# A change to a kernel

A Trainium2 kernel in raw Bass. Each change is traced through the code before it is run; then its result is given, and at the end why.

## The inputs

From the reference program:

~~~python
D_MODEL = 2048
BATCH = 1
SEQ = 256
DEPTH = 1
CHUNK = 64
N_MIXERS = 3
HEAD_DIM = 64
ROPE_THETA = 10000.0
MAX_START_FRAME = 4096
RMS_EPS = 1e-6
SUBLN_EPS = 1e-5
MASK_VALUE = -1e30
SWA_WINDOW = 128
SWA_WINDOW_CHUNKS = SWA_WINDOW // CHUNK
SWA_Q_HEADS = D_MODEL // HEAD_DIM
SWA_KV_HEADS = 8
SWA_GROUP = SWA_Q_HEADS // SWA_KV_HEADS
DIFF_HEADS = D_MODEL // (2 * HEAD_DIM)
DIFF_Q_BLOCK = 128
RWKV_HEAD = 64
RWKV_HEADS = D_MODEL // RWKV_HEAD
RWKV_DECAY_LORA = 96
RWKV_AAA_LORA = 96
RWKV_GATE_LORA = 256
RWKV_LNX_EPS = 64e-5
FFN_HIDDEN = ((8 * D_MODEL // 3 + 255) // 256) * 256
N_SWA_LAYERS = (DEPTH + N_MIXERS - 1) // N_MIXERS
N_DIFF_LAYERS = (DEPTH + N_MIXERS - 2) // N_MIXERS
N_RWKV_LAYERS = DEPTH // N_MIXERS
kernel_name = "hybrid_swa_diff_rwkv7_adaln_sandwich"
~~~

The reference program's inputs, by name, type and shape:

~~~text
x: float32 [1, 256, 2048]
c: float32 [1, 2048]
positions: int32 [1, 256]
mod_w: float32 [1, 2048, 12288]
mod_b: float32 [1, 12288]
norm_g: float32 [1, 4, 2048]
ffn_w_in: float32 [1, 2048, 11264]
ffn_w_out: float32 [1, 5632, 2048]
swa_w_qkv: float32 [1, 2048, 3072]
swa_w_o: float32 [1, 2048, 2048]
swa_sinks: float32 [1, 32]
diff_w_qkv: float32 [0, 2048, 6144]
diff_w_o: float32 [0, 2048, 2048]
diff_lambda: float32 [0, 4, 64]
diff_subln_g: float32 [0, 128]
rwkv_mu: float32 [0, 6, 2048]
rwkv_w_rkv: float32 [0, 3, 2048, 2048]
rwkv_w_o: float32 [0, 2048, 2048]
rwkv_w0: float32 [0, 2048]
rwkv_w1: float32 [0, 2048, 96]
rwkv_w2: float32 [0, 96, 2048]
rwkv_a0: float32 [0, 2048]
rwkv_a1: float32 [0, 2048, 96]
rwkv_a2: float32 [0, 96, 2048]
rwkv_g1: float32 [0, 2048, 256]
rwkv_g2: float32 [0, 256, 2048]
rwkv_k_k: float32 [0, 2048]
rwkv_k_a: float32 [0, 2048]
rwkv_r_k: float32 [0, 32, 64]
rwkv_lnx_g: float32 [0, 2048]
rwkv_lnx_b: float32 [0, 2048]
~~~

## The kernel

This version passes the check below. Parts that the changes do not touch are left out, as marked.

~~~python
from contextlib import ExitStack
import concourse.bass as bass
from concourse import mybir
P = 128
F32 = mybir.dt.float32
F32R = mybir.dt.float32r
I32 = mybir.dt.int32
ACT = mybir.ActivationFunctionType
ALU = mybir.AluOpType
AX = mybir.AxisListType
D = 2048
T = 256
HB = T // P
KT = D // P
N = 512
NB = D // N
HD = 64
HALF = HD // 2
CHUNK = 64
QH = D // HD
KVH = 8
KVW = KVH * HD
# ... lines 23 to 25 left out
SCALE = float(HD) ** -0.5
# ... lines 27 to 31 left out
MHALF = D // 2
# ... lines 33 to 39 left out
PI_IN = 3.1415925
TWO_PI = (6.28125, 0.0019350051879882812, 3.0199188e-07)
ROUND = 12582912.0
def after(q, s, n=1):
    return q + (s + n) // 4, (s + n) % 4
def build(nc, x, crow, cT, mod_h, pos, invf, mod_w, modbT, gT, w_qkv, w_o, sinks, w_in, w_out, out):
    with ExitStack() as ctx:
        def sb(name, shape, dt=F32):
            return ctx.enter_context(nc.sbuf_tensor(name, shape, dt))
        def sem(name):
            return ctx.enter_context(nc.semaphore(name))
# ... lines 51 to 54 left out
        cb = sb("cb", [P, D])
# ... lines 56 to 59 left out
        gcol = sb("gcol", [P, 4, KT])
        mbias = sb("mbias", [P, 6 * KT])
# ... lines 62 to 64 left out
        ropeC = sb("ropeC", [P, HB, HD])
        ropeS = sb("ropeS", [P, HB, HD])
        mask = sb("mask", [P, 3 * CHUNK])
        sinkp = sb("sinkp", [P, 2 * QH])
        sinkn = sb("sinkn", [P, 2 * QH])
# ... lines 70 to 73 left out
        kst = sb("kst", [P, HB, 2, 2, HD])
        vst = sb("vst", [P, HB, 2, HD])
# ... lines 76 to 78 left out
        den = sb("den", [P, 2, HB, 4])
# ... lines 80 to 84 left out
        nT = at("nT", 48, [P, KT, T])
        posi = at("posi", 72, [P, HB], I32)
        posf = at("posf", 73, [P, HB])
        freq = at("freq", 74, [P, HALF])
# ... lines 89 to 95 left out
        qs = at("qs", 32, [P, HB, N])
# ... lines 97 to 100 left out
        s0 = at("s0", 50, [P, 2, 4, P])
        s1 = at("s1", 54, [P, 2, 4, 2 * P])
        pT = at("pT", 62, [P, 2, 3, 4, P])
        vr = at("vr", 74, [P, HB, KVW])
        rtmp = at("rtmp", 62, [P, HB, N])
# ... lines 106 to 108 left out
        diag1 = at("diag1", 72, [P, 8, P])
        junk = at("junk", 76, [P, N])
        hf = at("hf", 76, [P, 2, 4 * P])
        guT = at("guT", 0, [P, FT, T])
        diag3 = at("diag3", 44, [P, 8, P])
        sg = at("sg", 72, [P, HB, N])
        gu = at("gu", 76, [P, HB, N])
        ps = ctx.enter_context(nc.psum_tensor("ps", [P, 8, N], F32))
        def gated(b, e):
            k = 16 + 2 * (NB * b + e)
            return guT[:, k:k + 2].rearrange("p k t -> p (k t)")
        w_loaded = [sem(f"w_loaded{s}") for s in range(WRING)]
        hi_done, lo_done = sem("hi_done"), sem("lo_done")
        pe_done = sem("pe_done")
        m_loaded = [sem(f"m_loaded{s}") for s in range(MRING)]
        g_loaded = [sem(f"g_loaded{s}") for s in range(GRING)]
# ... lines 125 to 131 stand in the diff
        silu_c = sem("silu_c")
        setup = sem("setup")
        sines = sem("sines")
        tables = sem("tables")
        xsq, xms, xrs, xn, xt, nT_done = (sem(n) for n in ("xsq", "xms", "xrs", "xn", "xt", "nT_done"))
        a1, hf_done, hhi_done, h_ready = (sem(n) for n in ("a1", "hf_done", "hhi_done", "h_ready"))
        half_done, half_evac = sem("half_done"), sem("half_evac")
        rope_a, rope_b, rope_c = sem("rope_a"), sem("rope_b"), sem("rope_c")
        zeros, k_staged, v_staged = sem("zeros"), sem("k_staged"), sem("v_staged")
# ... lines 141 to 148 stand in the diff
        ysq, ychain, yms, yrs, z_done = sem("ysq"), sem("ychain"), sem("yms"), sem("yrs"), sem("z_done")
        x1_done, x1sq, n2_act, n2_dve, n2_pe = (sem(n) for n in ("x1_done", "x1sq", "n2_act", "n2_dve", "n2_pe"))
        hf2, hhi2, h2_ready, h2p_ready, a2 = (sem(n) for n in ("hf2", "hhi2", "h2_ready", "h2p_ready", "a2"))
        f_half, silu_done, gu_done, gu_pe, guT_done = (
            sem(n) for n in ("f_half", "silu_done", "gu_done", "gu_pe", "guT_done"))
        gk_hi, gk_lo = sem("gk_hi"), sem("gk_lo")
        y2_bank, y2sq, y2sum, y2ms, y2rs, y2_step, y2_pool, stored = (
            sem(n) for n in ("y2_bank", "y2sq", "y2sum", "y2ms", "y2rs", "y2_step", "y2_pool", "stored"))
        def piece_of(j):
            return 2 * (j // 4) + j % 2, j // 2 % 2
        block = ctx.enter_context(nc.Block())
        @block.sync
        def _(sp):
            def load_w(q, s, src, first=False):
                if not first:
                    for done in (hi_done, lo_done):
                        sp.wait_ge(done, 4 * q + s - 3)
                sp.dma_start(raw[:, s], src).then_inc(w_loaded[s], 16)
# ... lines 167 to 171 left out
            def load_m(n, j):
# ... lines 173 to 177 left out
                src = mod_w[bass.ds(4 * (n - 8) + f, 1), :, half * MHALF:(half + 1) * MHALF]
                sp.dma_start(mraw[:, j % 4], src.rearrange("a p k -> p (a k)")).then_inc(m_loaded[j % 4], 16)
# ... lines 180 to 187 left out
            sp.dma_start(cb[:, :], crow).then_inc(cb_in, 16)
# ... lines 189 to 203 left out
            def beside(i, w, cols, n, last=False):
# ... lines 205 to 211 left out
                if last:
# ... lines 213 to 218 left out
            beside(6, (w_o, w_o), (0, 1), 15, last=True)
# ... lines 220 to 247 left out
            with sp.Fori(0, FT // 4) as i:
                for s in range(4):
                    src = w_out.rearrange("(k s p) (a n) -> s p k a n", p=P, s=4, n=N)[s][:, bass.ds(i, 1)]
                    load_w(G_F2 // 4 + i, s, src)
            for b in range(HB):
                for e in range(NB):
                    if e < POOL_ADDS[b]:
                        sp.wait_ge(y2_pool, POOL_ADDS[0] * b + e + 1)
                    else:
                        sp.wait_ge(y2_step, 5 * b + NB + e - POOL_ADDS[b] + 1)
                    cs = slice(e * N, (e + 1) * N)
                    sp.dma_start(out[b * P:(b + 1) * P, cs], x1[:, b, cs]).then_inc(stored, 16)
            sp.wait_ge(stored, 16 * NB * HB)
        @block.scalar
        def _(act):
            A = nc.scalar.activation
            def hi(q, s):
                act.wait_ge(w_loaded[s], 16 * (q + 1))
                if not (isinstance(q, int) and 4 * q + s < SRING):
                    act.wait_ge(pe_done, 4 * q + s - 1)
# ... lines 268 to 274 stand in the diff
            A(ccz[:, :, 0], ccol[:, :], ACT.Silu).then_inc(silu_c, 1)
            act.wait_ge(x_in, 32)
            for b in range(HB):
                A(nT[:, 8 * b:8 * b + 8].rearrange("p k t -> p (k t)"), x0[:, b], ACT.Square,
                  accum_out=ssq[:, b, 0:1]).then_inc(xsq, 1)
# ... lines 280 to 307 stand in the diff
                for g in range(3 * c, 3 * c + 3):
                    hi(g // 4, g % 4)
# ... lines 310 to 315 stand in the diff
                    if e == 2 and b == 0:
                        act.wait_ge(rope_c, 1)
                    A(dst[:, b], ps[:, 2 * e + b], ACT.Copy).then_inc(half_evac, 1)
                if e == 0:
                    hi(3, 0)
            def probs(i, u, between=None):
                act.wait_ge(m_ready, 2 * i + u + 1)
                for b in range(HB):
                    for h in range(4):
                        s = s0[:, u, h] if b == 0 else s1[:, u, h, CHUNK:]
                        p = A(s, s, ACT.Exp, bias=negm[:, u, b, h:h + 1], scale=SCALE,
                              accum_out=den[:, u, b, h:h + 1])
                    if b == 0 and between is not None:
                        between()
                p.then_inc(p_exp, 1)
# ... lines 331 to 342 stand in the diff
                        act.wait_ge(pt_pe, 6 * i + 3 * u + part + 1)
                        A(pT[:, u, part].rearrange("p h t -> p (h t)"), ps[:, 3 + 2 * u + part if part else 2 + u],
                          ACT.Copy).then_inc(pt_act, 1)
            def oT_out(i):
                for u in range(2):
                    act.wait_ge(pv_pe, 2 * i + u + 1)
                    A(oThi[:, bass.ds(4 * i + 2 * u, 2)].rearrange("p a t -> p (a t)"), ps[:, 6 + u],
                      ACT.Copy).then_inc(oThi_done, 1)
            def attention(i, first, last):
                q = 3 + i
                hi(*after(q, 0))
                if not first:
                    normalise(i - 1)
                hi(*after(q, 1))
                if not first:
# ... lines 358 to 360 left out
                for e in range(2):
                    act.wait_ge(qk_pe, 3 * i + e + 1)
                    A(qT[:, 2 * e:2 * e + 2].rearrange("p a t -> p (a t)"), ps[:, 2 + e],
                      ACT.Copy).then_inc(qT_done, 1)
                act.wait_ge(qk_pe, 3 * i + 3)
                A(kT[:].rearrange("p u t -> p (u t)"), ps[:, 4], ACT.Copy).then_inc(kT_done, 1)
                if not first:
                    oT_out(i - 1)
                if last:
# ... lines 370 to 373 left out
                def evac_q(b):
                    if b == 0:
                        act.wait_ge(rope_c, i + 2)
                    half_ready(half_done, i + 4, q, b)
                    A(qs[:, b], ps[:, b], ACT.Copy).then_inc(half_evac, 1)
# ... lines 379 to 381 left out
            def evac_y(w):
                for b in range(HB):
                    half_ready(half_done, 7 + w, 6 + w, b)
                    yb = y[:, b, bass.ds(w * N, N)]
                    A(yb, ps[:, b], ACT.Copy).then_inc(half_evac, 1)
                    act.wait_ge(half_evac, 12 + 2 * w + b + 1)
                    if not (isinstance(w, int) and w == b == 0):
                        act.wait_ge(ysq, 2 * w + b)
                    A(junk[:, :], yb, ACT.Square, accum_out=ssq[:, b, bass.ds(w, 1)]).then_inc(ysq, 1)
# ... lines 391 to 394 left out
            normalise(3)
# ... lines 396 to 398 left out
            def grow_evac(rnd, b0, n0):
                for e in range(2):
                    act.wait_ge(diag_pe, n0 + 2 * rnd + e + 1)
                    A(grow[:, bass.ds((2 * rnd + e) * N, N)], ps[:, b0 + e],
                      ACT.Copy).then_inc(grow_done, 1)
# ... lines 404 to 411 left out
            def squares_y3(b):
                half_ready(half_done, 10, 9, b)
                A(y[:, b, 3 * N:], ps[:, b], ACT.Square, accum_out=ssq[:, b, 3:4]).then_inc(ysq, 1)
            def squares_x1(b):
                for e in range(4):
                    cs = slice(e * N, (e + 1) * N)
                    act.wait_ge(x1_done, 4 * b + e + 1)
                    A(y[:, b, cs], x1[:, b, cs], ACT.Square, accum_out=ssq[:, b, e:e + 1]).then_inc(x1sq, 1)
            def h2_hi(*steps):
                for n in steps:
                    b, r = H2_STEPS[n]
                    act.wait_ge(hf2, n + 1)
                    A(hThi[:, 4 * r:4 * r + 4, b * P:(b + 1) * P],
                      hf[:, n % 2].rearrange("p (k t) -> p k t", t=P), ACT.Copy).then_inc(hhi2, 1)
# ... lines 426 to 433 left out
            A(y[:, 1, 0:D // 2], x1[:, 1, 0:D // 2], ACT.Copy, scale=rstd[:, 3:4]).then_inc(n2_act, 1)
# ... lines 435 to 437 left out
            def f1(i, first, tail):
                q = 10 + 2 * i
                for u in range(2):
                    for s in range(4):
# ... lines 442 to 445 left out
                        if u == 0 and s == 1 and not first:
                            act.wait_ge(gu_pe, 2 * i - 1)
                            A(guT[:, bass.ds(4 * i - 4, 4), 0:P],
                              ps[:, 6].rearrange("p (k t) -> p k t", t=P), ACT.Copy).then_inc(guT_done, 1)
                        if u == 0 and s == 3:
                            if not first:
                                act.wait_ge(gu_done, 2 * i)
                            for b in range(HB):
                                half_ready(f_half, 2 * i + 1, q, b)
                                A(sg[:, b], ps[:, b], ACT.Silu).then_inc(silu_done, 1)
                        if tail and u == 1 and s in (0, 2):
                            grow_evac(s // 2, 4, 4)
            def gk(i, s):
                act.wait_ge(pe_done, G_F2 + 4 * i + s - 3)
                if isinstance(i, int) and i == 0 and s == 0:
                    act.wait_ge(guT_done, 2 * (FB - 1))
                A(hThi[:, s], guT[:, bass.ds(4 * i + s, 1)].rearrange("p k t -> p (k t)"),
                  ACT.Copy).then_inc(gk_hi, 1)
# ... lines 464 to 468 left out
            A(guT[:, 4 * FB - 4:4 * FB, 0:P], ps[:, 6].rearrange("p (k t) -> p k t", t=P),
              ACT.Copy).then_inc(guT_done, 1)
# ... lines 471 to 484 left out
            for n in range(HB * NB):
                act.wait_ge(y2_bank, n + 1)
                A(guT[:, 2 * n:2 * n + 2].rearrange("p k t -> p (k t)"), ps[:, n], ACT.Square,
                  accum_out=ssq[:, n // NB, n % NB:n % NB + 1]).then_inc(y2sq, 1)
        @block.vector
        def _(dve):
# ... lines 491 to 495 left out
            def mod(n, j):
                f, half = piece_of(j)
                done = MPN * (n - 8)
                dst = modT[:, bass.ds(4 * n + f, 1)]
                dve.wait_ge(m_loaded[j % 4], 16 * (2 * (n - 8) + j // 4 + 1))
                if half:
                    dve.wait_ge(acc_step, done + j - 1)
                V.tensor_tensor_reduce(mraw[:, j % 4], mraw[:, j % 4], cb[:, half * MHALF:(half + 1) * MHALF],
                                       1.0, dst if half else mbias[:, bass.ds(4 * n + f, 1)],
                                       ALU.mult, ALU.add, dst).then_inc(acc_step, 1)
            count = [0]
            def link(ins):
                count[0] += 1
                ins.then_inc(setup, 1)
                dve.wait_ge(setup, count[0])
            V.memset(ccz[:, :, :], 0.0).then_inc(cz_zero, 1)
            V.memset(ones[:, :], 1.0)
            V.memset(mhalf[:, :], -0.5)
            V.memset(mask[0:CHUNK, 0:2 * CHUNK], 0.0)
            V.memset(mask[CHUNK:P, CHUNK:], 0.0)
            V.memset(mask[CHUNK:P, 0:CHUNK], MASKED)
            V.memset(mask[0:CHUNK, 2 * CHUNK:], MASKED).then_inc(consts, 1)
# ... lines 518 to 540 stand in the diff
                ks = slice(4 * c, 4 * c + 4)
                dve.wait_ge(reduced, 2 * c + 2)
                V.tensor_tensor(modT[:, 0:2 * KT].rearrange("p (s k) -> p s k", s=2)[:, :, ks],
                                ps[:, 6:8, 0:4],
                                mbias[:, 0:2 * KT].rearrange("p (s k) -> p s k", s=2)[:, :, ks],
                                ALU.add).then_inc(mod_added, 1)
                dve.wait_ge(mod_added, c + 1)
                V.scalar_tensor_tensor(acol[:, ks], modT[:, KT + 4 * c:KT + 4 * c + 4], 1.0, gcol[:, 0, ks],
                                       ALU.add, ALU.mult).then_inc(a1, 1)
                dve.wait_ge(a1, c + 1)
                for k in range(4 * c, 4 * c + 4):
                    ins = V.tensor_scalar(nT[:, k], nT[:, k], acol[:, k:k + 1], modT[:, k:k + 1],
                                          ALU.mult, ALU.add)
                ins.then_inc(hf_done, 1)
            def h_lo(c):
                dve.wait_ge(hhi_done, c + 1)
                V.tensor_tensor(hTlo[:, 4 * c:4 * c + 4], nT[:, 4 * c:4 * c + 4],
# ... lines 558 to 576 stand in the diff
                    dve.wait_ge(silu_c, 2)
                    first_mod(8, range(0, 2))
# ... lines 579 to 584 stand in the diff
            lo(2, 3)
            keys = rope_parts(0, 2, kr[:])
            next(keys)
            first_mod(8, range(5, 8))
            next(keys)
            lo(3, 0)
            def max_and_sinks(i, between=None):
                def second(u):
                    V.tensor_tensor(s1[:, u, :, CHUNK:].rearrange("p (e m) k -> p e m k", e=2),
                                    ps[:, 4 + 2 * u:6 + 2 * u, 0:6 * CHUNK].rearrange("p e (m k) -> p e m k", m=2),
                                    mask[:].unsqueeze(1).unsqueeze(1).broadcast_to([P, 2, 2, 3 * CHUNK]),
                                    ALU.add).then_inc(sc_read, 1)
                def first_half(u):
                    V.tensor_tensor(s0[:, u].rearrange("p (e m) k -> p e m k", e=2),
                                    ps[:, 2:4, u * 256:(u + 1) * 256].rearrange("p e (m k) -> p e m k", m=2),
                                    mask[:, CHUNK:].unsqueeze(1).unsqueeze(1).broadcast_to([P, 2, 2, P]),
                                    ALU.add).then_inc(sc_read, 1)
                for u in range(2):
# ... lines 603 to 610 left out
                    V.tensor_reduce(mx[:, u, 0], s0[:, u], AX.X, ALU.max).then_inc(rmax, 1)
                    V.tensor_reduce(mx[:, u, 1], s1[:, u, :, CHUNK:], AX.X, ALU.max).then_inc(rmax, 1)
                    dve.wait_ge(rmax, 4 * i + 2 * u + 2)
                    V.scalar_tensor_tensor(negm[:, u].rearrange("p b h -> p (b h)"),
                                           mx[:, u].rearrange("p b h -> p (b h)"), -SCALE,
                                           sinkn[:, bass.ds(16 * i + 8 * u, 8)], ALU.mult,
                                           ALU.min).then_inc(m_ready, 1)
                    dve.wait_ge(m_ready, 2 * i + u + 1)
                    V.tensor_tensor(esink[:, u].rearrange("p b h -> p (b h)"),
                                    negm[:, u].rearrange("p b h -> p (b h)"),
                                    sinkp[:, bass.ds(16 * i + 8 * u, 8)], ALU.add).then_inc(es_sum, 1)
            def denominator(i, u):
                dve.wait_ge(p_exp, 2 * i + u + 1)
                dve.wait_ge(es_done, 2 * i + u + 1)
                V.tensor_tensor(den[:, u], den[:, u], esink[:, u], ALU.add).then_inc(den_sum, 1)
                dve.wait_ge(den_sum, 2 * i + u + 1)
                V.reciprocal(den[:, u], den[:, u]).then_inc(r_ready, 1)
            def oT_lo(i):
                for u in range(2):
                    dve.wait_ge(oThi_done, 2 * i + u + 1)
                    V.tensor_tensor(oTlo[:, bass.ds(4 * i + 2 * u, 2)].rearrange("p a t -> p (a t)"), ps[:, 6 + u],
                                    oThi[:, bass.ds(4 * i + 2 * u, 2)].rearrange("p a t -> p (a t)").bitcast(F32),
                                    ALU.subtract).then_inc(oT_ready, 1)
            def attention(i, first, last):
                q = 3 + i
                m1, m2 = 9 + 2 * i, 10 + 2 * i
                def m(which, *js):
# ... lines 638 to 646 stand in the diff
                lo(*after(q, 1))
                m(1, 5, 6, 7)
                lo(*after(q, 2))
                m(2, 0)
                if not first:
                    oT_lo(i - 1)
                m(2, 1, 2, 3)
                max_and_sinks(i, None if last else lambda: lo(*after(q, 3)))
                m(2, 4)
                denominator(i, 0)
                m(2, 5)
                if last:
                    denominator(i, 1)
                    lo(*after(q, 3))
                m(2, 6, 7)
            attention(0, True, False)
# ... lines 663 to 670 left out
            V.tensor_tensor(vcol[:, :], modT[:, 2 * KT:3 * KT], gcol[:, 1], ALU.mult).then_inc(vc, 1)
            for j in range(4, 8):
                mod(17, j)
            for w in range(1, 3):
                for s, js in enumerate(((0, 1, 2), (3, 4), (5, 6), (7,))):
# ... lines 676 to 678 left out
            def gate(cols, count):
                dve.wait_ge(grow_done, count)
                V.tensor_tensor(y[:, :, cols], y[:, :, cols],
                                grow[:, cols].unsqueeze(1).broadcast_to([P, HB, cols.stop - cols.start]),
                                ALU.mult).then_inc(z_done, 1)
            def z_last(b):
                dve.wait_ge(ysq, 7 + b)
                V.tensor_tensor(y[:, b, 3 * N:], ps[:, b], grow[:, 3 * N:], ALU.mult).then_inc(z_done, 1)
            def norm_y(b):
                dve.wait_ge(ysq, 7 + b)
                V.tensor_scalar(stat[:, 6 + b:7 + b], ssq[:, b, 3:4], 1.0 / D, stat[:, 4 + b:5 + b], ALU.mult,
                                ALU.add).then_inc(yms, 1)
            def residual(b):
                dve.wait_ge(z_done, 3 + b)
                dve.wait_ge(yrs, 2 * b + 1)
                for e in range(4):
                    cs = slice(e * N, (e + 1) * N)
                    V.scalar_tensor_tensor(x1[:, b, cs], y[:, b, cs], rstd[:, b:b + 1], x1[:, b, cs], ALU.mult,
                                           ALU.add).then_inc(x1_done, 1)
# ... lines 698 to 700 left out
                V.tensor_reduce(stat[:, b:b + 1], ssq[:, b], AX.X, ALU.add).then_inc(ychain, 1)
                dve.wait_ge(ychain, 3 + b)
                V.tensor_scalar(stat[:, 8 + b:9 + b], stat[:, b:b + 1], 1.0 / D, RMS_EPS, ALU.mult,
                                ALU.add).then_inc(yms, 1)
            def norm_x1(b, e):
                dve.wait_ge(yrs, 2 * b + 2)
                cs = slice(e * D // 2, (e + 1) * D // 2)
                V.tensor_scalar(y[:, b, cs], x1[:, b, cs], rstd[:, 2 + b:3 + b], None, ALU.mult).then_inc(n2_dve, 1)
            def h2_mod(*steps):
                for n in steps:
# ... lines 711 to 714 left out
                    for t in range(4):
                        k = 4 * r + t
                        ins = V.tensor_scalar(hf[:, n % 2, t * P:(t + 1) * P],
                                              ps[:, H2_BANKS[4 * b + r], t * P:(t + 1) * P],
                                              acol[:, k:k + 1], modT[:, 3 * KT + k:3 * KT + k + 1],
                                              ALU.mult, ALU.add)
# ... lines 721 to 729 left out
            dve.wait_ge(half_evac, 16)
# ... lines 731 to 735 left out
            V.tensor_reduce(stat[:, 12:14], ssq[:, :, 0:3], AX.X, ALU.add).then_inc(ychain, 1)
            dve.wait_ge(ychain, 1)
            V.tensor_scalar(stat[:, 4:6], stat[:, 12:14], 1.0 / D, RMS_EPS, ALU.mult, ALU.add).then_inc(ychain, 1)
# ... lines 739 to 741 left out
            V.scalar_tensor_tensor(acol[:, :], modT[:, 4 * KT:5 * KT], 1.0, gcol[:, 2], ALU.add,
                                   ALU.mult).then_inc(a2, 1)
# ... lines 744 to 766 left out
            def f1(i, first, with_mod, tail):
# ... lines 768 to 781 left out
                for b in range(HB):
                    if b == 0:
                        dve.wait_ge(f_half, 2 * i + 2)
                    else:
                        dve.wait_ge(pe_done, 4 * (q + 1) + 4)
                    dve.wait_ge(silu_done, 2 * i + b + 1)
                    V.tensor_tensor(gu[:, b], sg[:, b], ps[:, 2 + b], ALU.mult).then_inc(gu_done, 1)
# ... lines 789 to 797 left out
            V.tensor_tensor(vcol[:, :], modT[:, 5 * KT:6 * KT], gcol[:, 3], ALU.mult).then_inc(vc, 1)
# ... lines 799 to 817 left out
            for b in range(HB):
                dve.wait_ge(y2sq, NB * (b + 1))
                V.tensor_reduce(stat[:, 2 + b:3 + b], ssq[:, b], AX.X, ALU.add).then_inc(y2sum, 1)
                dve.wait_ge(y2sum, b + 1)
                V.tensor_scalar(stat[:, 10 + b:11 + b], stat[:, 2 + b:3 + b], 1.0 / D, RMS_EPS, ALU.mult,
                                ALU.add).then_inc(y2ms, 1)
                dve.wait_ge(y2rs, b + 1)
                for e in range(NB):
                    V.scalar_tensor_tensor(gated(b, e), ps[:, NB * b + e], rstd[:, 4 + b:5 + b],
                                           grow[:, e * N:(e + 1) * N], ALU.mult, ALU.mult).then_inc(y2_step, 1)
                for e in range(POOL_ADDS[b], NB):
                    cs = slice(e * N, (e + 1) * N)
                    dve.wait_ge(y2_step, 5 * b + e + 1)
                    V.tensor_tensor(x1[:, b, cs], x1[:, b, cs], gated(b, e), ALU.add).then_inc(y2_step, 1)
        @block.gpsimd
        def _(pool):
            G = nc.gpsimd
            def inv_root(dst, src, done):
                G.tensor_tensor(dst, src, mhalf[:, :], ALU.pow).then_inc(done, 1)
            G.memset(ident[:, :], 0.0).then_inc(id_zero, 1)
            pool.wait_ge(id_zero, 1)
            G.affine_select(out=ident[:, :], in_=ident[:, :], compare_op=ALU.not_equal, fill=1.0, base=0,
                            pattern=[[-1, P]], channel_multiplier=1).then_inc(id_done, 1)
            pool.wait_ge(consts, 1)
# ... lines 842 to 865 stand in the diff
                    pool.wait_ge(qk_pe, 3 * i)
                for twin in range(2):
                    G.tensor_copy(kst[:, :, :, twin], kr[:, :, bass.ds(2 * i * HD, 2 * HD)]
                                  .rearrange("p b (h d) -> p b h d", d=HD)).then_inc(k_staged, 1)
                if first:
                    pool.wait_ge(half_evac, 4)
                else:
# ... lines 873 to 882 stand in the diff
            attention(3, False, True)
            def diagonals(dst, rnd):
                G.tensor_tensor(dst[:], ident[:].unsqueeze(1).broadcast_to([P, 8, P]),
                                vcol[:, bass.ds(8 * rnd, 8)].unsqueeze(2).broadcast_to([P, 8, P]),
                                ALU.mult).then_inc(diag_done, 1)
            pool.wait_ge(vc, 1)
            pool.wait_ge(v_staged, 4)
            diagonals(diag1, 0)
            pool.wait_ge(diag_pe, 2)
            diagonals(diag1, 1)
            def rstds(n):
                pool.wait_ge(yms, n + 1)
                dst, src = n % 2 * 2 + n // 2, 6 + n % 2 * 2 + n // 2
                inv_root(rstd[:, dst:dst + 1], stat[:, src:src + 1], yrs)
            def h2_lo(n):
                b, r = H2_STEPS[n]
                pool.wait_ge(hhi2, n + 1)
                G.tensor_tensor(hTlo[:, 4 * r:4 * r + 4, b * P:(b + 1) * P],
# ... lines 901 to 916 left out
            for b in range(HB):
                pool.wait_ge(y2ms, b + 1)
                inv_root(rstd[:, 4 + b:5 + b], stat[:, 10 + b:11 + b], y2rs)
                for e in range(POOL_ADDS[b]):
                    cs = slice(e * N, (e + 1) * N)
                    pool.wait_ge(y2_step, 5 * b + e + 1)
                    G.tensor_tensor(x1[:, b, cs], x1[:, b, cs], gated(b, e), ALU.add).then_inc(y2_pool, 1)
        @block.tensor
        def _(pe):
# ... lines 926 to 929 left out
            def three(dst, hi, lo, s, n, start, stop):
                mm(dst, hi, whi[:, s % 2, n], start=start, stop=False)
                mm(dst, hi, wlo[:, s % 2, n], start=False, stop=False)
                return mm(dst, lo, whi[:, s % 2, n], start=False, stop=stop)
            def project(q, s, hT, lT, bank, half_sig, bank_free=None, slot=None, halves=(0, 1)):
                r = s if slot is None else slot
                split_ready(q, r)
                for b in halves:
                    if s == 0 and bank_free is not None:
                        pe.wait_ge(bank_free[0], bank_free[1] + b)
                    for t in range(WP):
                        k = WP * s + t
                        last = three(ps[:, bank + b], hT[:, k, b * P:(b + 1) * P], lT[:, k, b * P:(b + 1) * P],
                                     r, t, k == 0, k == KT - 1)
                    if s == 3 and b == 0:
                        last.then_inc(half_sig, 1)
                if 1 in halves:
                    last.then_inc(pe_done, 1)
            def turn(dst, src):
                return nc.tensor.transpose(dst, src, ident[:, :])
            def sums(n):
                for j in range(GP):
                    p = GP * n + j
                    pe.wait_ge(g_loaded[p % GRING], 16 * (p // GRING + 1))
                    if n >= 2 and j == 0:
                        pe.wait_ge(mod_added, n // 2)
                    for t in range(4):
                        last = mm(ps[32 * t:32 * t + 32, 6 + n % 2], ccz[:, 4 * j + t],
                                  graw[p % GRING][:, t * N:(t + 1) * N], start=j == 0, stop=j == GP - 1)
                    last.then_inc(g_step, 1)
            def columns(n):
                pe.wait_ge(g_evac, n + 1)
                for f in range(4):
# ... lines 963 to 968 stand in the diff
                pe.wait_ge(xn, b + 1)
                for r in range(4):
                    if 4 * b + r >= 6:
                        pe.wait_ge(nT_done, 4 * b + r - 5)
# ... lines 973 to 983 stand in the diff
                for e in range(3):
                    g = 3 * c + e
                    if e == 2 and c < 3:
                        columns(2 * c + 2)
                    if e < 2 or c == 3:
                        project(g // 4, c, hThi, hTlo, 2 * e, half_done, slot=g % 4)
                        if c < 3:
                            sums(2 * c + 2 + e)
                    else:
                        project(g // 4, c, hThi, hTlo, 2 * e, half_done, slot=g % 4, halves=(0,))
                        columns(2 * c + 3)
# ... lines 995 to 1011 stand in the diff
                                     s1[:, u, h, part * P:(part + 1) * P])
                        t.then_inc(pt_pe, 1)
            def outputs(i):
                pe.wait_ge(pt_act, 6 * i + 6)
                pe.wait_ge(v_staged, i + 1)
                for u in range(2):
                    for e in range(2):
                        o = ps[e * HD:(e + 1) * HD, 6 + u].rearrange("p (m b t) -> p m b t", m=2, b=HB)
                        heads = slice(2 * e, 2 * e + 2)
                        mm(o[:, :, 0], vst[:, 0, u], pT[:, u, 0, heads], start=True, stop=True)
                        mm(o[:, :, 1], vst[:, 0, u], pT[:, u, 1, heads], start=True, stop=False)
                        t = mm(o[:, :, 1], vst[:, 1, u], pT[:, u, 2, heads], start=False, stop=True)
                    t.then_inc(pv_pe, 1)
            def attention(i, first, last):
                q = 3 + i
                hT, lT = (oThi, oTlo) if last else (hThi, hTlo)
                def piece(s, halves=(0, 1)):
                    if last:
                        pe.wait_ge(oT_ready, 2 * s + 2)
                    project(q, s, hT, lT, 0, half_done, (half_evac, 2 * (3 + i) - 1), halves=halves)
# ... lines 1032 to 1053 left out
                if not last:
# ... lines 1055 to 1057 left out
                for u in range(2):
                    if not first:
                        pe.wait_ge(oT_ready, 2 * (i - 1) + u + 1)
                    for e in range(2):
                        rows = slice(e * HD, (e + 1) * HD)
                        for m in range(2):
# ... lines 1064 to 1066 left out
                            t = mm(ps[:, 4 + 2 * u + e, m * 192:(m + 1) * 192], qT[rows, pr, P:2 * P],
                                   kT[rows, u, CHUNK:], start=True, stop=True)
                    t.then_inc(sc_pe, 1)
                piece(2, (0, 1) if last else (1,))
                if last:
# ... lines 1072 to 1079 left out
            def spread(src, rnd, bank, n0):
                pe.wait_ge(diag_done, n0 // 2 + rnd + 1)
                for e in range(2):
                    for k in range(4):
                        t = mm(ps[:, bank + e, k * P:(k + 1) * P], ones[:, :], src[:, 4 * e + k],
                               start=True, stop=True)
                    t.then_inc(diag_pe, 1)
            with pe.Fori(1, 3) as w:
                for s in range(4):
                    project(6 + w, s, oThi, oTlo, 0, half_done, (half_evac, 2 * (6 + w) - 1))
                    if s == 1:
                        spread(diag1, w - 1, 2, 0)
            def project9(s, halves=(0, 1)):
                project(9, s, oThi, oTlo, 0, half_done, (half_evac, 17), halves=halves)
# ... lines 1094 to 1098 left out
            def norm_turn(b):
                for r in range(4):
# ... lines 1101 to 1111 left out
                    for t in range(4):
                        k = 4 * r + t
                        last = turn(ps[:, bank, t * P:(t + 1) * P], y[:, b, k * P:(k + 1) * P])
                    last.then_inc(n2_pe, 1)
            norm_turn(0)
            def gu_turn(i):
                for b in range(HB):
                    pe.wait_ge(gu_done, 2 * (i - 1) + b + 1)
                    for t in range(4):
                        last = turn(ps[:, 6 + b, t * P:(t + 1) * P], gu[:, b, t * P:(t + 1) * P])
                    last.then_inc(gu_pe, 1)
# ... lines 1123 to 1152 left out
            def f2(i, first, end):
# ... lines 1154 to 1157 left out
                def part(s, b):
                    tok = slice(b * P, (b + 1) * P)
                    for n in range(NB):
# ... lines 1161 to 1168 left out
                        last = three(ps[:, 4 * b + n], hThi[:, s, tok], hTlo[:, s, tok], s, n,
                                     first and s == 0, end and s == 3)
                        if end and s == 3:
                            last.then_inc(y2_bank, 1)
                    return last
                for s in range(4):
                    hidden_ready(s)
                    for b in range(HB):
                        last = part(s, b)
                    if not (end and s == 3):
                        last.then_inc(pe_done, 1)
# ... lines 1180 to 1183 left out
SETUP_ANGLES = 17
POOL_ADDS = (3, 2)
X_BANKS = (0, 1, 2, 3, 4, 5, 0, 1)
# ... lines 1187 to 1189 left out
def kernel(**inputs):
# ... lines 1191 to 1202 left out
    power = np.arange(0, HD, 2, dtype=np.float32) / np.float32(HD)
    invf = (np.float32(1.0) / np.power(np.float32(10000.0), power)).astype(np.float32)
    sinks = np.asarray(inputs["swa_sinks"])[0].reshape(4, 2, 2, 2).transpose(0, 1, 3, 2)
    sinks = np.repeat(sinks[:, :, None], HB, axis=2).reshape(1, 2 * QH)
    arrays = {
        "x": x,
        "crow": np.ascontiguousarray(np.broadcast_to(np.asarray(inputs["c"])[0], (P, D))),
# ... lines 1210 to 1212 left out
        "pos": np.ascontiguousarray(np.asarray(inputs["positions"])[0].reshape(HB, P).T),
        "invf": np.ascontiguousarray(np.broadcast_to(invf, (P, HALF))),
        "mod_w": np.ascontiguousarray(np.asarray(inputs["mod_w"])[0][:, 2 * D:].T.reshape(4 * KT, P, D)),
        "modbT": cols(inputs["mod_b"][0]),
        "gT": np.ascontiguousarray(gains),
        "w_qkv": blocks(inputs["swa_w_qkv"]),
        "w_o": blocks(inputs["swa_w_o"]),
        "sinks": np.ascontiguousarray(np.broadcast_to(sinks, (P, 2 * QH))),
# ... lines 1221 to 1232 left out
~~~

## The check

Each version is built for the chip and then run in the instruction-level simulator with its race detector on. The run must end, and the outputs must be finite and agree with the reference within bounds. A version can fail by a data race, a semaphore race, a deadlock, NaN or inf, wrong values, a read of memory that it has not written, or a refusal by the build. The simulator fills memory that was never written with NaN and refuses most reads of bytes that still belong to an earlier tile. The race detector takes semaphore waits and drains, with what follows from them, as order. Queue order serves between TensorE's matmuls and transposes, except in the row-tile case below; on another engine it does not order a compute instruction's write after an earlier compute instruction's read, whatever the distance. It also counts as data races, when nothing orders them, two engines on one PSUM bank and 32-partition quadrant, reads included; two matmuls from different row tiles of one tiling mode into one bank and quadrant; and two Pool instructions in which different Q7 cores both read or both write the same 16 partitions, the cores being counted from each operand's start partition. A wait on an engine's compute instruction covers its earlier compute instructions. Most reads of SBUF or PSUM bytes last written under another tensor's name are refused, padding included.

## Change 1, to the kernel above

~~~diff
--- before.py
+++ after.py
@@ -125,7 +125,7 @@
         acc_step = sem("acc_step")
         cz_zero, g_step, g_evac, reduced, mod_added = (
             sem(n) for n in ("cz_zero", "g_step", "g_evac", "reduced", "mod_added"))
-        cb_in = sem("cb_in")
+        cb_in, g_in = sem("cb_in"), sem("g_in")
         c_in, k_in, x_in, x1_in = sem("c_in"), sem("k_in"), sem("x_in"), sem("x1_in")
         consts = sem("consts")
         id_zero, id_done = sem("id_zero"), sem("id_done")
@@ -141,8 +141,8 @@
         qk_pe, qT_done, kT_done = sem("qk_pe"), sem("qT_done"), sem("kT_done")
         sc_pe, sc_read, rmax, m_ready, es_sum, es_done = (
             sem(n) for n in ("sc_pe", "sc_read", "rmax", "m_ready", "es_sum", "es_done"))
-        p_exp, den_sum, r_ready, p_act, p_pool = (
-            sem(n) for n in ("p_exp", "den_sum", "r_ready", "p_act", "p_pool"))
+        p_exp, den_sum, r_ready, p_act = (
+            sem(n) for n in ("p_exp", "den_sum", "r_ready", "p_act"))
         pt_pe, pt_act = sem("pt_pe"), sem("pt_act")
         pv_pe, oThi_done, oT_ready = sem("pv_pe"), sem("oThi_done"), sem("oT_ready")
         vc, diag_done, diag_pe, grow_done = sem("vc"), sem("diag_done"), sem("diag_pe"), sem("grow_done")
@@ -268,7 +268,9 @@
                 A(whi[:, s % 2], raw[:, s], ACT.Copy).then_inc(hi_done, 1)
             for b in range(HB):
                 act.dma_start(x0[:, b], x[b * P:(b + 1) * P, :]).then_inc(x_in, 16)
-            for dst, src in ((posi, pos), (freq, invf), (gcol, gT), (mbias, modbT), (sinkp, sinks)):
+            for dst, src in ((gcol, gT), (mbias, modbT)):
+                act.dma_start(dst[:], src).then_inc(g_in, 16)
+            for dst, src in ((posi, pos), (freq, invf), (sinkp, sinks)):
                 act.dma_start(dst[:], src).then_inc(k_in, 16)
             act.wait_ge(c_in, 16)
             act.wait_ge(cz_zero, 1)
@@ -280,28 +282,23 @@
             for b in range(HB):
                 act.wait_ge(xrs, b + 1)
                 A(x0[:, b], x0[:, b], ACT.Copy, scale=rstd[:, b:b + 1]).then_inc(xn, 1)
-            for b in range(HB):
-                for r in range(4):
-                    act.wait_ge(xt, 4 * b + r + 1)
-                    A(nT[:, 4 * r:4 * r + 4, b * P:(b + 1) * P],
-                      ps[:, X_BANKS[4 * b + r]].rearrange("p (k t) -> p k t", t=P), ACT.Copy).then_inc(nT_done, 1)
-            act.wait_ge(setup, 12)
-            A(ropeC[:, :, 0:HALF], ropeC[:, :, 0:HALF], ACT.Sin).then_inc(sines, 1)
-            A(ropeS[:, :, HALF:], ropeS[:, :, HALF:], ACT.Sin).then_inc(sines, 1)
-            def half_ready(sig, count, q, b):
-                if b == 0:
-                    act.wait_ge(sig, count)
-                else:
-                    act.wait_ge(pe_done, 4 * q + 4)
             def sums_out(n):
                 act.wait_ge(g_step, GP * (n + 1))
                 if n >= 2:
                     act.wait_ge(reduced, n - 1)
                 A(gacc[:, n % 2], ps[:, 6 + n % 2], ACT.Copy).then_inc(g_evac, 1)
             sums_out(0)
+            for b in range(HB):
+                for r in range(4):
+                    act.wait_ge(xt, 4 * b + r + 1)
+                    A(nT[:, 4 * r:4 * r + 4, b * P:(b + 1) * P],
+                      ps[:, X_BANKS[4 * b + r]].rearrange("p (k t) -> p k t", t=P), ACT.Copy).then_inc(nT_done, 1)
+            def half_ready(sig, count, q, b):
+                if b == 0:
+                    act.wait_ge(sig, count)
+                else:
+                    act.wait_ge(pe_done, 4 * q + 4)
             sums_out(1)
-            act.wait_ge(cb_in, 16)
-            A(cb[:, :], cb[:, :], ACT.Silu).then_inc(silu_c, 1)
             for c in range(4):
                 act.wait_ge(hf_done, c + 1)
                 A(hThi[:, 4 * c:4 * c + 4], nT[:, 4 * c:4 * c + 4], ACT.Copy).then_inc(hhi_done, 1)
@@ -310,6 +307,12 @@
                 if c < 3:
                     sums_out(2 * c + 2)
                     sums_out(2 * c + 3)
+                if c == 0:
+                    act.wait_ge(cb_in, 16)
+                    A(cb[:, :], cb[:, :], ACT.Silu).then_inc(silu_c, 1)
+                    act.wait_ge(setup, SETUP_ANGLES)
+                    A(ropeC[:, :, 0:HALF], ropeC[:, :, 0:HALF], ACT.Sin).then_inc(sines, 1)
+                    A(ropeS[:, :, HALF:], ropeS[:, :, HALF:], ACT.Sin).then_inc(sines, 1)
             for e, dst in enumerate((qs, vr, qs)):
                 for b in range(HB):
                     act.wait_ge(half_done if b == 0 else pe_done, e + 1 if b == 0 else 10 + e)
@@ -331,12 +334,13 @@
                 act.wait_ge(es_sum, 2 * i + u + 1)
                 A(esink[:, u], esink[:, u], ACT.Exp).then_inc(es_done, 1)
             def normalise(i):
-                act.wait_ge(r_ready, 2 * i + 2)
-                for b in range(HB):
-                    for h in range(4):
-                        s = s1[:, 1, h, CHUNK:] if b else s0[:, 1, h]
-                        p = A(s, s, ACT.Copy, scale=den[:, 1, b, h:h + 1])
-                    p.then_inc(p_act, 1)
+                for u in range(2):
+                    act.wait_ge(r_ready, 2 * i + u + 1)
+                    for b in range(HB):
+                        for h in range(4):
+                            s = s1[:, u, h, CHUNK:] if b else s0[:, u, h]
+                            p = A(s, s, ACT.Copy, scale=den[:, u, b, h:h + 1])
+                        p.then_inc(p_act, 1)
             def pT_out(i):
                 for u in range(2):
                     for part in range(3):
@@ -518,23 +522,6 @@
             def first_mod(n, js):
                 for j in js:
                     mod(n, j)
-            dve.wait_ge(k_in, 80)
-            link(V.tensor_copy(posf[:, :], posi[:, :]))
-            link(V.tensor_tensor(ropeS[:, :, HALF:], posf[:, :].unsqueeze(2).broadcast_to([P, HB, HALF]),
-                                 freq[:, :].unsqueeze(1).broadcast_to([P, HB, HALF]), ALU.mult))
-            link(V.tensor_scalar(sinkn[:, :], sinkp[:, :], -1.0, None, ALU.mult))
-            turns = ropeC[:, :, HALF:]
-            ang, angc = ropeS[:, :, HALF:], ropeC[:, :, 0:HALF]
-            link(V.tensor_scalar(angc, ang, 0.0, None, ALU.add))
-            for r, shift in ((ang, 0.0), (angc, 0.25)):
-                link(V.tensor_scalar(turns, r, 1.0 / (2.0 * 3.141592653589793), shift, ALU.mult, ALU.add))
-                link(V.tensor_scalar(turns, turns, ROUND, -ROUND, ALU.add, ALU.add))
-                for part in TWO_PI:
-                    link(V.scalar_tensor_tensor(r, turns, -part, r, ALU.mult, ALU.add))
-            link(V.tensor_scalar(angc, angc, 1.5707963267948966, PI_IN, ALU.add, ALU.min))
-            link(V.tensor_scalar(angc, angc, -PI_IN, None, ALU.max))
-            link(V.tensor_scalar(ang, ang, PI_IN, -PI_IN, ALU.min, ALU.max))
-            assert count[0] == SETUP_ANGLES
             dve.wait_ge(xsq, 2)
             V.tensor_scalar(stat[:, 12:14], ssq[:, :, 0], 1.0 / D, RMS_EPS, ALU.mult, ALU.add).then_inc(xms, 1)
             def modulate(c):
@@ -558,19 +545,22 @@
                                 hThi[:, 4 * c:4 * c + 4].bitcast(F32), ALU.subtract).then_inc(h_ready, 1)
             def rope_parts(n, half_count, dst):
                 dve.wait_ge(half_evac, half_count)
+                x4 = qs[:].rearrange("p b (h d) -> p b h d", d=HD)
+                t4 = rtmp[:].rearrange("p b (h d) -> p b h d", d=HD)
                 V.tensor_tensor(dst.rearrange("p b (h d) -> p b h d", d=HD),
                                 qs[:].rearrange("p b (h d) -> p b h d", d=HD),
                                 ropeC[:].unsqueeze(2).broadcast_to([P, HB, 8, HD]), ALU.mult).then_inc(rope_a, 1)
+                for a, b in ((0, HALF), (HALF, 0)):
+                    V.tensor_tensor(t4[:, :, :, a:a + HALF], x4[:, :, :, b:b + HALF],
+                                    ropeS[:, :, a:a + HALF].unsqueeze(2).broadcast_to([P, HB, 8, HALF]),
+                                    ALU.mult).then_inc(rope_b, 1)
                 yield
                 dve.wait_ge(rope_a, n + 1)
                 dve.wait_ge(rope_b, 2 * n + 2)
                 V.tensor_tensor(dst, dst, rtmp[:], ALU.add).then_inc(rope_c, 1)
                 yield
-            dve.wait_ge(sines, 2)
-            V.tensor_copy(ropeC[:, :, HALF:], ropeC[:, :, 0:HALF])
-            V.tensor_scalar(ropeS[:, :, 0:HALF], ropeS[:, :, HALF:], -1.0, None,
-                            ALU.mult).then_inc(tables, 1)
             dve.wait_ge(nT_done, 8)
+            dve.wait_ge(g_in, 32)
             for c in range(4):
                 modulate(c)
                 if c == 3:
@@ -579,6 +569,29 @@
                 h_lo(c)
                 for g in range(3 * c, 3 * c + (2 if c == 3 else 3)):
                     lo(g // 4, g % 4)
+                if c == 0:
+                    dve.wait_ge(k_in, 48)
+                    link(V.tensor_copy(posf[:, :], posi[:, :]))
+                    link(V.tensor_tensor(ropeS[:, :, HALF:], posf[:, :].unsqueeze(2).broadcast_to([P, HB, HALF]),
+                                         freq[:, :].unsqueeze(1).broadcast_to([P, HB, HALF]), ALU.mult))
+                    link(V.tensor_scalar(sinkn[:, :], sinkp[:, :], -1.0, None, ALU.mult))
+                    turns = ropeC[:, :, HALF:]
+                    ang, angc = ropeS[:, :, HALF:], ropeC[:, :, 0:HALF]
+                    link(V.tensor_scalar(angc, ang, 0.0, None, ALU.add))
+                    for r, shift in ((ang, 0.0), (angc, 0.25)):
+                        link(V.tensor_scalar(turns, r, 1.0 / (2.0 * 3.141592653589793), shift, ALU.mult, ALU.add))
+                        link(V.tensor_scalar(turns, turns, ROUND, -ROUND, ALU.add, ALU.add))
+                        for part in TWO_PI:
+                            link(V.scalar_tensor_tensor(r, turns, -part, r, ALU.mult, ALU.add))
+                    link(V.tensor_scalar(angc, angc, 1.5707963267948966, PI_IN, ALU.add, ALU.min))
+                    link(V.tensor_scalar(angc, angc, -PI_IN, None, ALU.max))
+                    link(V.tensor_scalar(ang, ang, PI_IN, -PI_IN, ALU.min, ALU.max))
+                    assert count[0] == SETUP_ANGLES
+                if c == 1:
+                    dve.wait_ge(sines, 2)
+                    V.tensor_copy(ropeC[:, :, HALF:], ropeC[:, :, 0:HALF])
+                    V.tensor_scalar(ropeS[:, :, 0:HALF], ropeS[:, :, HALF:], -1.0, None,
+                                    ALU.mult).then_inc(tables, 1)
             dve.wait_ge(h_ready, 4)
             V.memset(s1[:, :, :, 0:CHUNK], 0.0).then_inc(zeros, 1)
             first_mod(8, range(2, 5))
@@ -638,9 +651,9 @@
                     for j in js:
                         mod(m1 - 1 + which, j)
                 turned = rope_parts(1 + i, 2 * (3 + i), qr[:])
-                next(turned)
                 if not first:
                     denominator(i - 1, 1)
+                next(turned)
                 lo(*after(q, 0))
                 next(turned)
                 m(1, 0, 1, 2, 3, 4)
@@ -842,24 +855,8 @@
             pool.wait_ge(xms, 1)
             for b in range(HB):
                 inv_root(rstd[:, b:b + 1], stat[:, 12 + b:13 + b], xrs)
-            def rope(n, half_count):
-                pool.wait_ge(half_evac, half_count)
-                x4 = qs[:].rearrange("p b (h d) -> p b h d", d=HD)
-                t4 = rtmp[:].rearrange("p b (h d) -> p b h d", d=HD)
-                for a, b in ((0, HALF), (HALF, 0)):
-                    G.tensor_tensor(t4[:, :, :, a:a + HALF], x4[:, :, :, b:b + HALF],
-                                    ropeS[:, :, a:a + HALF].unsqueeze(2).broadcast_to([P, HB, 8, HALF]),
-                                    ALU.mult).then_inc(rope_b, 1)
-            pool.wait_ge(tables, 1)
-            rope(0, 2)
-            def normalise(i):
-                pool.wait_ge(r_ready, 2 * i + 1)
-                for b, p in enumerate((s0[:, 0], s1[:, 0, :, CHUNK:])):
-                    G.tensor_tensor(p, p, den[:, 0, b].unsqueeze(2).broadcast_to([P, 4, P + b * CHUNK]),
-                                    ALU.mult).then_inc(p_pool, 1)
             def attention(i, first, last):
                 q = 3 + i
-                rope(1 + i, 2 * (3 + i))
                 if first:
                     pool.wait_ge(rope_c, 1)
                 else:
@@ -873,10 +870,6 @@
                     pool.wait_ge(pv_pe, 2 * i)
                 G.tensor_copy(vst[:], vr[:, :, bass.ds(2 * i * HD, 2 * HD)]
                               .rearrange("p b (h d) -> p b h d", d=HD)).then_inc(v_staged, 1)
-                if last:
-                    normalise(i)
-                if not last:
-                    normalise(i)
             attention(0, True, False)
             with pool.Fori(1, 3) as i:
                 attention(i, False, False)
@@ -963,6 +956,8 @@
                     last = mm(ps[:, 6 + n % 2, f:f + 1], gacc[:, n % 2, f * P:(f + 1) * P], ones[:, 0:1],
                               start=True, stop=True)
                 last.then_inc(reduced, 1)
+            pe.wait_ge(silu_c, 1)
+            sums(0)
             pe.wait_ge(id_done, 1)
             pe.wait_ge(consts, 1)
             for b in range(HB):
@@ -973,11 +968,8 @@
                     for t in range(4):
                         last = turn(ps[:, X_BANKS[4 * b + r], t * P:(t + 1) * P], x0[:, b, (4 * r + t) * P:(4 * r + t + 1) * P])
                     last.then_inc(xt, 1)
-            pe.wait_ge(nT_done, 8)
-            pe.wait_ge(silu_c, 1)
-            sums(0)
+            columns(0)
             sums(1)
-            columns(0)
             columns(1)
             for c in range(4):
                 pe.wait_ge(h_ready, c + 1)
@@ -995,17 +987,11 @@
                         project(g // 4, c, hThi, hTlo, 2 * e, half_done, slot=g % 4, halves=(1,))
             def p_turned(i):
                 for u in range(2):
-                    if u == 0:
-                        pe.wait_ge(p_pool, 2 * i + 1)
-                    else:
-                        pe.wait_ge(p_act, 2 * i + 1)
+                    pe.wait_ge(p_act, 4 * i + 2 * u + 1)
                     for h in range(4):
                         t = turn(ps[:, 2 + u, h * P:(h + 1) * P], s0[:, u, h])
                     t.then_inc(pt_pe, 1)
-                    if u == 0:
-                        pe.wait_ge(p_pool, 2 * i + 2)
-                    else:
-                        pe.wait_ge(p_act, 2 * i + 2)
+                    pe.wait_ge(p_act, 4 * i + 2 * u + 2)
                     for part in range(2):
                         for h in range(4):
                             t = turn(ps[:, 4 + 2 * u + part, h * P:(h + 1) * P],
~~~

### Trace

1. Inventory, in diff order.
 - New semaphore `g_in`; `p_pool` dropped.
 - ACT: the small DMAs split into `g_in` (gcol, mbias) and `k_in` (posi, freq, sinkp). `sums_out(0)` moves before the nT copies (bank 6, gacc). The cb Silu and both Sin calls move into c == 0, with `setup` raised from 12 to `SETUP_ANGLES`. `normalise` covers u = 0 and 1.
 - DVE: the angle chain moves to c == 0 and the table copies to c == 1. `rope_parts` gains the two rtmp products (`rope_b`). `wait_ge(g_in, 32)` is added. `denominator(i - 1, 1)` goes before the first `next(turned)`.
 - Pool: `rope` and `normalise` removed, with waits on `tables`, `half_evac` and `r_ready`.
 - PE: `sums(0)` before the transposes, `columns(0)` before `sums(1)`, `nT_done, 8` removed, `p_turned` on `p_act`.

2. DMA counts. Two transfers give `g_in` 32 and three give `k_in` 48; both waits ask for the full total, which is what the Trainium skill's DMA page requires before data counts as landed. First reads: `modulate(0)` reads mbias and gcol after `g_in` 32. posi, freq and sinkp are read after `k_in` 48. Later `mod` calls read mbias after the same wait. These close.

3. Link count: 3, then angc 1 makes 4, two passes of 1 + 1 + 3 make 14, three clamps make 17. `SETUP_ANGLES = 17`, so the assert holds. The old ACT threshold of 12 was helped by nT_done, which hung on xms after the chain; that help is gone, but ACT now waits for 17, so Sin starts after the last clamp.

4. Does ACT in c == 0 wait on a DVE that waits on ACT? ACT order is hhi_done 1, hi for g = 0..2, `sums_out(2)`, `sums_out(3)`, cb Silu, then setup 17. DVE order is modulate(0), h_lo(0), lo for g = 0..2, then the links. The los need ACT's his and PE progress, which come before ACT's setup wait. PE's `sums(2)` needs mod_added 1, given in modulate(0). `columns(2)` needs g_evac 3 and `columns(3)` g_evac 4, both before ACT stalls. DVE then waits for sines 2 at the end of c == 1, and ACT issued both before c = 1. No cycle. The last trip, c = 3, waits for `silu_c` 2, given in ACT's c == 0.

5. Prologue on PE. `sums(0)` waits for `silu_c` 1, the ccz Silu, itself behind cz_zero 1, so the zeros of ccz are there. It reads graw after g_loaded and does not need ident or ones. Both silu increments come from ACT, ccz first, so 1 cannot be met by cb. `sums(0)` writes bank 6; the transposes use X_BANKS 0 to 5. `sums_out(0)` reads bank 6 after g_step GP while PE writes banks 0 to 5. `columns(0)` writes bank 6 after g_evac 1 and uses ones after `consts`. `sums(1)` takes bank 7. DVE reads banks 6 and 7 after reduced 2, and `sums(2)` waits for mod_added 1.

6. What did `pe.wait_ge(nT_done, 8)` protect? Projections overwrite banks 0 to 5, which ACT's nT copies read. PE now waits for h_ready 1, whose DVE producer follows `dve.wait_ge(nT_done, 8)`. That closes the banks. ACT's write of gacc[:, 0] now precedes the end of the x0 transposes. Whether gacc shares bytes with x0 stands in left-out lines; likewise whether anything overlays posi and freq (72 to 75) in the longer window. Printed neighbours: nT is 48 to 64; vr at 74 and pT up to 74 are written only after all of DVE's c loop.

7. Tables read on DVE with no wait on `tables`. Are the ropeS and ropeC writes ordered before `rope_parts`? They are issued in c == 1. DVE later executes `dve.wait_ge(h_ready, 4)`, on its own h_lo(3), which covers its earlier instructions. This matters because the Trainium skill's VectorE page says the DRAIN alone does not make a same-engine read-after-write safe. The wait supplies the order, for ropeS[:, :, 0:HALF] too.

8. rtmp is 4 KiB at 62 to 66; nT ends at 64 and pT spans 62 to 74. For keys, the write follows half_evac 2, and DVE's last nT reads are covered by h_ready 4, ACT's by hhi_done. For trip i, the write follows `half_evac` 2(3 + i). Trip 0: 6, where ACT first waited for rope_c 1, so the previous rtmp and qs reads are over. Trip 1: 8, from `evac_q` of trip 0, behind rope_c 2. Trip 3: 12, behind rope_c 4. In trip 3, pT of pair 1 was read by outputs(1); ACT's `oT_out(1)` waited for pv_pe 4 before that `evac_q`. The addition waits for rope_a n + 1 and rope_b 2n + 2, which both products supply. pT_out(i - 1) later than rope_c depends on lines left out, and the diff leaves that relation as it was: the DVE read still ends at rope_c.

9. Operand form: the products have partition plus [2, 8, 32], the same depth as the printed ropeC product on DVE. All are SBUF fp32 and begin at partition 0, so both inputs share a quadrant.

10. `normalise` on ACT: p_act per pair is u0b0, u0b1, u1b0, u1b1. PE waits for 4i + 1, 2, 3, 4: pair 0 gives 1 to 4, pair 1 gives 5 to 8, pair 3 gives 13 to 16. The in-place reads of ACT's own Exp results follow r_ready 2i + u + 1, whose DVE chain waited for p_exp 2i + u + 1. den is covered likewise.

11. Write after read on ACT: `probs(i, 0)` writes den[:, 0], which `normalise(i - 1)` read. ACT queue order does not serve. `probs` waits for m_ready, from DVE's reading of scores after PE; PE's turns of pair i - 1 took p_act up to 4i and share banks 2 to 7 with the scores. The exact place of `p_turned` is left out, but u = 1 has used that chain already, and u = 0's waits sit in the same function.

12. Swapped denominator: it needs p_exp 2i and es_done 2i, all of ACT's trip i - 1. ACT's trip i - 1 asks of DVE only rope_c i + 1 and earlier los; even lo(q + 1, 0) is inside `max_and_sinks` of trip i - 1. No loop forms. ACT's `normalise(i - 1)` gets r_ready 2i - 1 from trip i - 1 and 2i from this moved call. At the end, DVE's last trip gives r_ready 7 and 8 for `normalise(3)`.

13. Pool without its waits. The kst copy still waits for rope_c 1, or qk_pe 3i. vst waits for half_evac 4 in the first trip and pv_pe 2i later. diag1 (72 to 76) over vr waits for v_staged 4; over pT it hangs on vc, which the removed r_ready wait never supplied either, since that came before pv_pe.

14. Weighing. No printed line leads to a failure. The riskiest new access is the DVE rtmp product over the nT and pT bytes, closed by `dve.wait_ge(half_evac, half_count)` with `act.wait_ge(rope_c, i + 2)` before it; next is the table read, closed by `dve.wait_ge(h_ready, 4)`. The residue is an unseen overlay of gacc, posi or freq, which would show as a data race. The forecast is that the version passes.

Verdict before the run: it passes the check (chance of passing: 83 in 100).

### Result

The version passed the check. It also gave the right result on a Trainium2 chip.

## Why change 1 passed

A near version failed with a semaphore race:

~~~text
SemaphoreRace: DVE (I-1918) waits for semaphore $125 k_in >= 32, which can be met by Activation (I-1005) (incremented it to 16), Activation (I-1006) (incremented it to 32) and also by Activation (I-1008) (incremented it to 64), Activation (I-1009) (incremented it to 80): on hardware the wait may pass after either.
~~~

From that version to this one:

~~~diff
--- before.py
+++ after.py
@@ -126,5 +126,5 @@
         cz_zero, g_step, g_evac, reduced, mod_added = (
             sem(n) for n in ("cz_zero", "g_step", "g_evac", "reduced", "mod_added"))
-        cb_in = sem("cb_in")
+        cb_in, g_in = sem("cb_in"), sem("g_in")
         c_in, k_in, x_in, x1_in = sem("c_in"), sem("k_in"), sem("x_in"), sem("x1_in")
         consts = sem("consts")
@@ -269,5 +269,7 @@
             for b in range(HB):
                 act.dma_start(x0[:, b], x[b * P:(b + 1) * P, :]).then_inc(x_in, 16)
-            for dst, src in ((gcol, gT), (mbias, modbT), (posi, pos), (freq, invf), (sinkp, sinks)):
+            for dst, src in ((gcol, gT), (mbias, modbT)):
+                act.dma_start(dst[:], src).then_inc(g_in, 16)
+            for dst, src in ((posi, pos), (freq, invf), (sinkp, sinks)):
                 act.dma_start(dst[:], src).then_inc(k_in, 16)
             act.wait_ge(c_in, 16)
@@ -559,5 +561,5 @@
                 yield
             dve.wait_ge(nT_done, 8)
-            dve.wait_ge(k_in, 32)
+            dve.wait_ge(g_in, 32)
             for c in range(4):
                 modulate(c)
@@ -569,5 +571,5 @@
                     lo(g // 4, g % 4)
                 if c == 0:
-                    dve.wait_ge(k_in, 80)
+                    dve.wait_ge(k_in, 48)
                     link(V.tensor_copy(posf[:, :], posi[:, :]))
                     link(V.tensor_tensor(ropeS[:, :, HALF:], posf[:, :].unsqueeze(2).broadcast_to([P, HB, HALF]),
~~~

The easiest place to break is the early wait before `modulate(0)`, which reads `mbias` and `gcol` while the loads of `posi`, `freq` and `sinkp` may still be in flight. The near version put all five loads on `k_in` and waited for 32. Its message says that I-1918 `can be met by` I-1005 and I-1006 `and also by` I-1008 and I-1009.

The deciding rule is in both the message and the Trainium skill's page on DMA bandwidth and descriptors. Each load adds to its semaphore in parts as up to 16 engines finish, and loads in flight together need not complete in the order of issue. A count of 32 out of a possible 80 therefore does not show that the first two loads have landed. A stale `gcol` or `mbias` on a chip is possible by that rule; the near version's chip behaviour is not run.

This version gives `gcol` and `mbias` their own `g_in`, and `dve.wait_ge(g_in, 32)` is the full total of two loads. The other three stay on `k_in`, and `dve.wait_ge(k_in, 48)` is again the full total. Neither wait can be met by a load it does not mean. The original kernel was safe because its only printed wait, `dve.wait_ge(k_in, 80)`, asked for all five.

The trace in hindsight. The forecast was right. Step 2 decided it: 2 loads give 32, 3 give 48, and both waits ask for the total.

Step 3 is false in "was helped by nT_done": ACT makes that signal itself. The help came from `act.wait_ge(xrs, b + 1)`, which depends on `xms`, issued after the old angle chain.

Step 12 is false in "asks of DVE only rope_c i + 1 and earlier los". ACT's trip i - 1 also needs `m_ready` and `es_sum` up to 2i, and `normalise(i - 2)` needs `r_ready` up to 2i - 2; DVE gives all of them before the moved call, so no cycle forms.

Steps 6, 8 and 11 left overlays and the places of `pT_out` and `p_turned` to unseen lines; the pass shows no race reported there.

To carry over. When a wait on a DMA semaphore is moved earlier so that it needs only some of the loads, check that each load on that semaphore that it does not count is ordered after the wait or after the increments that it counts; otherwise the wait has to ask for the full total, or those loads need a semaphore of their own.
